# A change to a kernel

A Trainium2 kernel in raw Bass. Each change is traced through the code before it is run; then its result is given, and at the end why.

## The inputs

From the reference program:

~~~python
D_MODEL = 1024
BATCH = 1
SEQ = 512
DEPTH = 2
N_MIXERS = 2
N_POOL_GROUPS = 4
POOL_GROUP = D_MODEL // N_POOL_GROUPS
POOL_WINDOWS = (2, 4, 8, 16)
N_HEADS = 16
QK_NOPE = 64
QK_ROPE = 32
V_HEAD = 64
Q_LORA = D_MODEL // 4
KV_LORA = D_MODEL // 8
ROPE_THETA = 10000.0
D_FF = 11 * D_MODEL // 4
Q_BLOCK = 128
EPS = 1e-6
N_MOD = 9
N_POOL_LAYERS = (DEPTH + 1) // 2
N_MLA_LAYERS = DEPTH // 2
ATTN_SCALE = (QK_NOPE + QK_ROPE) ** -0.5
HEAD_DIM = 64
SB_HEADS = 8
SB_WIDTH = SB_HEADS * HEAD_DIM
NSA_HEADS = 8
NSA_KV_HEADS = 2
NSA_GROUP = NSA_HEADS // NSA_KV_HEADS
NSA_WIDTH = NSA_HEADS * HEAD_DIM
NSA_KV_WIDTH = NSA_KV_HEADS * HEAD_DIM
NSA_BRANCHES = 3
CMP_LEN = 32
CMP_STRIDE = 16
CMP_HIDDEN = 256
SEL_BLOCK = 64
SEL_TOP_N = 8
WINDOW = 512
NORM_EPS = 1e-6
FORCED_BONUS = 1e4
NEG_INF = -1e30
N_IN = 4 * SB_WIDTH + NSA_WIDTH + 6 * NSA_KV_WIDTH + NSA_BRANCHES * NSA_HEADS + NSA_WIDTH + 2 * D_MODEL
_drawn_inputs = setup_inputs
def setup_inputs(seed=0):
    out = dict(first_inputs(seed))
    for name, value in second_inputs(seed + 1).items():
        if name != "x":
            out[name + "_2"] = value
    return out
def setup_inputs(seed=0):
    import zlib
    import numpy as np
    out = dict(_drawn_inputs(seed))
    spreads = {}
    factors = {'pool_b': 3.956,
     'mla_q_norm': 6.183,
     'norm_g_2': 8.0,
     'q_norm_g_2': 8.0,
     'k_norm_g_2': 8.0,
     'cmp_pe_2': 8.0,
     'cmp_b1_2': 8.0}
    for name, (base, spread) in spreads.items():
        noise = np.random.default_rng([zlib.crc32(name.encode()), seed]).standard_normal(out[name].shape)
        drawn = base * np.exp(spread * noise) if base else spread * noise
        out[name] = __import__('jax').numpy.asarray(drawn.astype(out[name].dtype))
    for name, factor in factors.items():
        out[name] = (out[name] * factor).astype(out[name].dtype)
    return out
~~~

## The kernel

This version passes the check below. Parts that the changes do not touch are left out, as marked.

~~~python
from contextlib import ExitStack
import numpy as np
import concourse.bass as bass
from concourse import mybir
ALU = mybir.AluOpType
ACT = mybir.ActivationFunctionType
AXX = mybir.AxisListType.X
F32 = mybir.dt.float32
F32R = mybir.dt.float32r
I32 = mybir.dt.int32
P = 128
D = 1024
S = 512
NC = D // P
# ... lines 15 to 28 left out
        self.sem, self.values, self.planned, self.given = sem, {}, 0, 0
# ... lines 30 to 37 left out
    def at(self, label):
        return self.values[label]
    def give(self, instruction, label):
        self.given += 1
        assert self.values[label] == self.given, (label, self.values[label], self.given)
        instruction.then_inc(self.sem, 1)
# ... lines 44 to 46 left out
class Chain:
    def __init__(self, engine, sem):
        self.engine, self.sem, self.n = engine, sem, 0
    def link(self, instruction):
        instruction.then_inc(self.sem, 1)
        self.n += 1
    def sync(self):
        self.engine.wait_ge(self.sem, self.n)
    def step(self, instruction):
        self.link(instruction)
# ... lines 57 to 59 left out
        self.at, self.n = {}, 0
    def add(self, name, n):
        self.at[name] = self.n
# ... lines 63 to 69 left out
    return c
IDENT, ONES, ONES64, PERM32, PERM64 = range(5)
# ... lines 72 to 78 stand in the diff
        def at(name, shape, dt=F32):
            size = 4 * int(np.prod(shape[1:]))
# ... lines 81 to 87 stand in the diff
        sq_base = top[0]
        sq = at("sq", [P, 2, S])
# ... lines 90 to 95 left out
        tb = at("tb", [P, 2, S])
# ... lines 97 to 106 left out
        ident = at("ident", [P, P])
# ... lines 108 to 112 left out
        top[0] = h_base
        y_ffn = at("y_ffn", [P, NC, S])
        top[0] = h_base
        pt2_hi = at("pt2_hi", [P, 2, 4, S], F32R)
        pt2_lo = at("pt2_lo", [P, 2, 4, S], F32R)
        top[0] = region
        a_hi = at("a_hi", [P, NF, S], F32R)
        a_lo = at("a_lo", [P, NF, S], F32R)
        ada_first = nc.alloc_sbuf_tensor_at("ada_first", [P, 2 * NC, D], F32, offset=region)
        ada_raw = at("ada_raw", [P, 2, D])
        ada_acc = at("ada_acc", [P, D])
        top[0] = region
# ... lines 125 to 132 left out
        psum = ctx.enter_context(nc.psum_tensor("psum", [P, 8, S], F32))
        def sem(name):
            return ctx.enter_context(nc.semaphore(name))
        raw_loaded = [sem("raw_loaded%d" % i) for i in range(RAW)]
# ... lines 137 to 142 stand in the diff
        ada_used, ada_sum, mod_ready = sem("ada_used"), sem("ada_sum"), sem("mod_ready")
        preloaded = sem("preloaded")
# ... lines 145 to 160 left out
        scaled = Signal(sem("scaled"))
        part_hi = Signal(sem("part_hi"))
        h_ready = Signal(sem("h_ready"))
# ... lines 164 to 188 left out
        def plan_post(L):
            F = (L, "post")
# ... lines 191 to 245 left out
        def split_hi(act, u):
# ... lines 247 to 251 left out
            act.activation(w_hi[:, u % RING], raw[:, u % RAW], ACT.Copy).then_inc(hi_ready, 1)
        def split_lo(dve, u, early=False):
# ... lines 254 to 256 left out
            dve.tensor_tensor(w_lo[:, u % RING], raw[:, u % RAW], w_hi[:, u % RING].bitcast(F32),
                              ALU.subtract).then_inc(lo_ready, 1)
        def split_hi_loop(act, i, per, u, products):
            act.wait_ge(raw_loaded[u % RAW], i * (16 * per // RAW) + 16 * (u // RAW + 1))
            act.wait_ge(prod.sem, products)
            act.activation(w_hi[:, u % RING], raw[:, u % RAW], ACT.Copy).then_inc(hi_ready, 1)
        def split_lo_loop(dve, i, per, u):
# ... lines 264 to 266 left out
            dve.tensor_tensor(w_lo[:, u % RING], raw[:, u % RAW], w_hi[:, u % RING].bitcast(F32),
                              ALU.subtract).then_inc(lo_ready, 1)
        def low_gpsimd(pool, u, i=None):
            pool.wait_ge(hi_ready, u + 1 if i is None else i * RING + (u + 1))
            pool.tensor_tensor(w_lo[:, u % RING], raw[:, u % RAW], w_hi[:, u % RING].bitcast(F32),
                               ALU.subtract).then_inc(lo_ready, 1)
# ... lines 273 to 281 left out
        def three_passes(pe, dst, weights, moving, first=True, last=True, skip=False):
            n, total = 0, 3 * len(weights)
            for wi, mi in ((0, 0), (1, 0), (0, 1)):
                for w, m in zip(weights, moving):
                    mm = pe.matmul(dst, w[wi], m[mi], start=(first and n == 0),
                                   stop=(last and n == total - 1), skip_group_check=skip)
                    n += 1
            return mm
# ... lines 290 to 297 left out
        def dense_first(pe, L, u, g, units, lag=4):
            for k in range(NC + lag):
                if k < NC:
                    pe.wait_ge(h_ready.sem, h_ready.at((L, k)))
# ... lines 302 to 317 left out
        class Preload:
            count = 0
        def preload(act, function):
            if Preload.count:
                act.wait_ge(preloaded, Preload.count)
# ... lines 323 to 325 left out
        def column_sums(pe, squares, b, place, first=False):
# ... lines 327 to 362 left out
        def pre_act(act, L, shift=None, between=None):
            for c in range(NC):
                act.wait_ge(scaled.sem, scaled.at((L, c)))
# ... lines 366 to 372 left out
        def scale_dve(dve, L, c, columns):
            if c >= 2:
                dve.wait_ge(h_ready.sem, h_ready.at((L, c - 2)))
            scaled.give(dve.scalar_tensor_tensor(out=tb[:, c % 2], in0=X[:, c], scalar=columns[:, c:c + 1],
                                                 in1=psum[:, 5], op0=ALU.mult, op1=ALU.mult), (L, c))
        def low_dve(dve, L, c, shift):
            dve.wait_ge(part_hi.sem, part_hi.at((L, c)))
# ... lines 380 to 385 left out
        def column_dve(dve, own_order, to, gains, index, weight=1.0):
# ... lines 387 to 391 left out
        def pre_dve(dve, L, columns, shift=None):
# ... lines 393 to 398 left out
        def post_chunk_act(act, L, n, g, y, scale=1.0 / 32, bias=0.0):
            F = (L, "post")
# ... lines 401 to 415 left out
        def post_chunk_dve(dve, own_order, L, n, g, y):
            F = (L, "post")
            before = gathered.at(F)
# ... lines 419 to 427 left out
            if n:
                dve.wait_ge(gathered.sem, before + n)
# ... lines 430 to 444 left out
        def post_pe(pe, L):
            F = (L, "post")
# ... lines 447 to 468 left out
        def add_squares_gpsimd(pool, L):
            F = (L, "post")
# ... lines 471 to 478 left out
        def post_act(act, L, ahead):
            F = (L, "post")
# ... lines 481 to 488 left out
        def post_dve(dve, own_order, L, y, after, columns, shift, ahead):
            F = (L, "post")
# ... lines 491 to 591 left out
        def ffn_pe(pe, L, segments, j2):
# ... lines 593 to 617 left out
            for i in range(2):
                for n in range(4):
                    for m in range(3):
# ... lines 621 to 628 left out
                        three_passes(pe, bank(g1 + n), unit_blocks(u1 + 3 * n + m, range(len(ks))),
                                     chunks_of(a_hi, a_lo, ks), first=(m == 0),
                                     last=(m == 2)).then_inc(prod.sem, 1)
# ... lines 632 to 635 left out
        def ffn_act(act, L, shift, segments):
# ... lines 637 to 644 left out
            def pair(i, q):
# ... lines 646 to 657 left out
                dst = a_hi[:, q] if i is None else a_hi[:, bass.ds(i * 4 + q, 1), :].rearrange("p a n -> p (a n)")
                act.activation(dst, tb[:, s], ACT.Copy).then_inc(part_hi.sem, 1)
# ... lines 660 to 678 left out
        def ffn_dve(dve, own_order, L, gains, mods, segments, j2):
# ... lines 680 to 687 left out
            def pair(i, q, j, rows):
# ... lines 689 to 701 left out
                dve.tensor_tensor(tb[:, s], ta[:, s], bank(g0 + 2 * q + 1), ALU.mult).then_inc(evac.sem, 1)
                dve.wait_ge(part_hi.sem, step(4, p0 + q + 1))
                f = slice(q, q + 1) if i is None else bass.ds(i * 4 + q, 1)
                dve.tensor_tensor(a_lo[:, f, :].rearrange("p a n -> p (a n)"), tb[:, s],
                                  a_hi[:, f, :].bitcast(F32).rearrange("p a n -> p (a n)"),
                                  ALU.subtract).then_inc(evac.sem, 1)
# ... lines 708 to 730 left out
        def pool_pe(pe, L):
            u, g = own[L, "u"], own[L, "g"]
            for group in range(4):
# ... lines 734 to 736 left out
                pe.wait_ge(h_ready.sem, h_ready.at((L, 2 * group + 1)))
# ... lines 738 to 749 left out
            pe.wait_ge(h_ready.sem, h_ready.at((L, "band")))
# ... lines 751 to 772 left out
        def pool_act(act, L, before):
            act.wait_ge(x_ready.sem, x_ready.at((before, 0)))
# ... lines 775 to 786 left out
            act.wait_ge(scaled.sem, scaled.at((L, "columns")))
# ... lines 788 to 790 left out
        def pool_dve(dve, own_order, L):
# ... lines 792 to 796 left out
            dve.wait_ge(part_hi.sem, part_hi.at((L, "band")))
# ... lines 798 to 804 left out
            for n in range(8):
# ... lines 806 to 808 left out
                cols = slice(512 * pair, 512 * pair + 512)
# ... lines 810 to 814 left out
        def plan_softmax(L, A):
            for k in range(4 * A["tasks"]):
                for signal in (scores, peak, probs, probs_scaled, turned, turned_hi, turned_lo):
                    signal.plan((L, k))
        def softmax_pe(pe, L, A, extra):
            last = 4 * A["tasks"]
            def do_scores(k):
                if k >= last:
# ... lines 823 to 826 left out
                scores.give(A["scores"](pe, t, i, psum[:, 4 + k % 2, 0:A["width"](t, i)]), (L, k))
            def turn(k):
# ... lines 829 to 832 left out
                elif A["bank7"] != "mla" and k == 1:
                    pe.wait_ge(std_ready.sem, std_ready.at(A["bank7"]))
# ... lines 835 to 843 stand in the diff
            do_scores(0)
            do_scores(1)
            for k in range(last):
# ... lines 847 to 849 left out
                if k >= 4 and k % 4:
                    values_pe(pe, L, A, k // 4 - 1, A["parts"].get(k % 4, ()))
                extra(pe, "pe", k, 1)
            values_pe(pe, L, A, A["tasks"] - 1, range(3))
            extra(pe, "pe", last)
        def values_pe(pe, L, A, t, passes):
            g, first, final, dst = A["group"](t)
            if 0 in passes:
# ... lines 858 to 871 stand in the diff
        def softmax_act(act, L, A, extra):
            last = 4 * A["tasks"]
            def hi(k):
                t, i = divmod(k, 4)
                act.wait_ge(turned.sem, turned.at((L, k)))
                if i == 0 and t >= A["slots"]:
                    act.wait_ge(prod.sem, prod.at(("pv", L, t - A["slots"])))
                rows = A["rows"](t)
                n = -(-A["width"](t, i) // P)
                turned_hi.give(act.activation(
                    A["place"](0, t, rows, n, i),
                    psum[0:rows, 6 + k % 2, 0:n * P].rearrange("p (a n) -> p a n", n=P), ACT.Copy), (L, k))
            extra(act, "act", -1)
            for k in range(last):
                t, i = divmod(k, 4)
                w = A["width"](t, i)
                act.wait_ge(peak.sem, peak.at((L, k)))
                if k >= 2:
                    act.wait_ge(turned.sem, turned.at((L, k - 2)))
                probs.give(act.activation(A["p"][:, k % 2, 0:w], psum[:, 4 + k % 2, 0:w], ACT.Exp,
# ... lines 892 to 897 left out
            hi(last - 1)
            extra(act, "act", last)
        def softmax_dve(dve, order, L, A, extra):
            last = 4 * A["tasks"]
            def maximum(k):
                if k >= last:
# ... lines 904 to 943 left out
        turned = Signal(sem("turned"))
# ... lines 945 to 953 left out
        top[0] = region
# ... lines 955 to 969 left out
        top[0] = on_base
# ... lines 971 to 973 left out
        top[0] = sq_base
        kv_hi = at("kv_hi", [P, S], F32R)
        kv_lo = at("kv_lo", [P, S], F32R)
        top[0] = mla_end
# ... lines 978 to 1176 left out
        def mla_pe(pe, L):
# ... lines 1178 to 1190 left out
            pe.wait_ge(h_ready.sem, h_ready.at((L, "cq", 1)))
# ... lines 1192 to 1198 left out
            for r in range(4):
                pe.wait_ge(evac.sem, evac.at(("g", g + r)))
                if r:
                    pe.wait_ge(scaled.sem, scaled.at((L, "rot", r - 2 if r >= 2 else "k")))
# ... lines 1203 to 1206 left out
            pe.wait_ge(h_ready.sem, h_ready.at((L, "rot", 3)))
# ... lines 1208 to 1219 left out
        def split_value_act(act, label, src, hi, factor=1.0):
            act.wait_ge(scaled.sem, scaled.at(label))
            part_hi.give(act.activation(hi, src, ACT.Copy, scale=factor), label)
        def split_value_dve(dve, label, src, hi, lo):
            dve.wait_ge(part_hi.sem, part_hi.at(label))
            h_ready.give(dve.tensor_tensor(lo, src, hi.bitcast(F32), ALU.subtract), label)
        def mla_act(act, order, L):
# ... lines 1227 to 1249 left out
            act.wait_ge(scaled.sem, scaled.at((L, "rot", "k")))
# ... lines 1251 to 1274 left out
        def mla_dve(dve, order, L):
# ... lines 1276 to 1297 left out
            dve.wait_ge(part_hi.sem, part_hi.at((L, "rot", "k")))
# ... lines 1299 to 1306 left out
            def by_cosine(r):
                dve.wait_ge(evac.sem, evac.at(("g", g + r)))
                dve.wait_ge(h_ready.sem, h_ready.at((L, "rot", r - 2 if r >= 2 else "k")))
                order.link(dve.tensor_tensor(tb[:, r % 2], rotary(r), mrope[:, 0], ALU.mult))
            def by_sine(r):
                dve.wait_ge(sums.sem, sums.at((L, "rot", r)))
# ... lines 1313 to 1323 left out
            dve.wait_ge(part_hi.sem, part_hi.at((L, "zeros")))
# ... lines 1325 to 1336 left out
        top[0] = region
# ... lines 1338 to 1352 left out
        sb_t = nc.alloc_sbuf_tensor_at("sb_t", [P, SB_ALL], F32, offset=ta_base)
        sb_w = nc.alloc_sbuf_tensor_at("sb_w", [P, SB_ALL], F32, offset=sq_base)
        assert top[0] <= nc.sbuf_usable_end, (top[0], nc.sbuf_usable_end)
        top[0] = hybrid
        cload = at("cload", [P, NCONSTR, P])
        top[0] = hybrid
        nq_hi = at("nq_hi", [P, 4, S], F32R)
# ... lines 1360 to 1368 stand in the diff
        zb = at("zb", [P, 4, S])
        rope_base = top[0]
# ... lines 1371 to 1373 left out
        f_lo_base = top[0]
        f_lo = at("f_lo", [P, 992], F32R)
# ... lines 1376 to 1383 stand in the diff
        halves = at("halves", [P, 24])
        pn_base = top[0]
        pn = at("pn", [P, 2, S])
        pt_base = top[0]
# ... lines 1388 to 1394 stand in the diff
        inv_hi = shared("inv_hi", std_base, [P, S], F32R)
        inv_lo = shared("inv_lo", rstd_base, [P, S], F32R)
        pick = shared("pick", zb_base + 4 * S, [P, 12 * 64], F32R)
        nf = at("nf", [P, 6, S])
        zk = at("zk", [P, 2, 2, S // 2])
        top[0] = pt_base
# ... lines 1401 to 1403 left out
        ma_first = nc.alloc_sbuf_tensor_at("ma_first", [P, 4, S], F32, offset=ta_base)
        gate_b = nc.alloc_sbuf_tensor_at("gate_b", [P, NC, S], F32, offset=region)
        top[0] = rope_base
        pt1.append([at("pt1b_hi", [P, 13, P], F32R), at("pt1b_lo", [P, 13, P], F32R)])
        assert top[0] <= kc_base
        top[0] = mod_base
# ... lines 1410 to 1412 left out
        top[0] = pt_base
# ... lines 1414 to 1416 left out
        top[0] = after_q
        mg_hi = at("mg_hi", [P, NC, S], F32R)
        mg_lo_two = at("mg_lo_two", [P, 2, S], F32R)
        mg_lo_six = nc.alloc_sbuf_tensor_at("mg_lo_six", [P, 6, S], F32R, offset=rope_base)
# ... lines 1421 to 1436 left out
        for kind, _, _ in MERGE:
# ... lines 1438 to 1594 left out
        def stream_ready(before, c):
            if isinstance(before, tuple):
                return evac.sem, evac.at(("g", own[before, "after"] + c))
            return x_ready.sem, x_ready.at((before, c))
# ... lines 1599 to 1630 left out
        def sb_pe(pe, L):
# ... lines 1632 to 1649 left out
            def accumulate(m):
                pe.wait_ge(softplus.sem, softplus.at((L, m)))
                for j, q, b, at_ in sb_blocks(L, m):
                    for jj in range(j, 4):
                        dst = psum[:, b, at_ + (jj - j) * P:at_ + S - j * P]
# ... lines 1655 to 1721 left out
        def sb_dve(dve, order, L):
# ... lines 1723 to 1733 left out
            def split_weights(m):
# ... lines 1735 to 1739 left out
                weights_lo.give(dve.tensor_tensor(lo, w, hi.bitcast(F32), ALU.subtract), (L, m))
            def out(p, phase):
                g = own[L, "sbg", p]
                if phase == 0:
                    dve.wait_ge(prod.sem, prod.at(("g", g)))
                    if p:
                        dve.wait_ge(h_ready.sem, h_ready.at((L, "ya", p - 1)))
                    dve.wait_ge(value.sem, value.at((L, "za", p)))
                    evac.give(dve.tensor_tensor(rstd[:], bank(g), za[:, p], ALU.mult), ("g", g))
                else:
                    dve.wait_ge(part_hi.sem, part_hi.at((L, "ya", p)))
                    h_ready.give(dve.tensor_tensor(ya_lo[:, p], rstd[:], ya_hi[:, p].bitcast(F32),
                                                   ALU.subtract), (L, "ya", p))
# ... lines 1753 to 1761 left out
        def nsa_attention(l):
# ... lines 1763 to 1765 left out
            def run(pe, t, i, dst):
                c, side, b = parts(t)
# ... lines 1768 to 1778 stand in the diff
                                     start=False, stop=True, skip_group_check=True)
                return pe.matmul(dst, crr[:, R_IDENT], crr[:, R_NEG31, 32 * i:32 * i + 32],
                                 start=False, stop=True, skip_group_check=True)
# ... lines 1782 to 1788 stand in the diff
                if t >= 12:
                    pe.wait_ge(evac.sem, evac.at(("g", own[L, "ng", t // 6 - 2])))
            def gate(t, i):
                c, side, b = parts(t)
                g = 8 * (1, 2, 0)[b] + 4 * side + c
                return gt[:, i, g:g + 1]
            return {
# ... lines 1796 to 1798 left out
                "moving": lambda m, t, rows, j: pt1[t % 2][m][0:rows, 4 * j:3 * j + 4, :]
                .rearrange("p a n -> p (a n)"),
                "rows": lambda t: P if t % 3 < 2 else 32, "blocks": lambda t: 4 if t % 3 < 2 else 1,
                "start": lambda t, j: j * P, "values": values, "ident": ident[:],
# ... lines 1803 to 1814 left out
        def merge_pe(pe, L, k):
            for x in range(MERGE_STEP * k, MERGE_STEP * (k + 1)):
# ... lines 1817 to 1824 left out
                moving = ((ya_hi, ya_lo) if kind == "a" else (h_hi, h_lo))[mi][:, c]
# ... lines 1826 to 1831 left out
        def merge_act(act, L, k):
            for f in merge_ends(k - 1):
# ... lines 1834 to 1837 left out
                if kind == "ga":
                    if i >= 2:
                        act.wait_ge(filled.sem, filled.at((L, MERGE.index(("a", i - 2, unit - i % 2 - 1)))))
                    dst = sq[:, i % 2]
                else:
                    dst = gate_b[:, i]
# ... lines 1844 to 1855 left out
        def nsa_extra(L):
            def run(eng, who, k, phase=0):
# ... lines 1858 to 1880 left out
                if who == "act":
                    eng.wait_ge(evac.sem, evac.at(("g", g)))
                    part_hi.give(eng.activation(nq_hi[:, c], rstd[:], ACT.Copy), (L, "yb", c))
                    return
                for s in steps:
                    if s == 0:
                        eng.wait_ge(prod.sem, prod.at(("g", g)))
                        if c:
                            eng.wait_ge(h_ready.sem, h_ready.at((L, "yb", c - 1)))
                        eng.wait_ge(value.sem, value.at((L, "zb", c)))
                        evac.give(eng.tensor_tensor(rstd[:], sparse_out(c), zb[:, c], ALU.mult), ("g", g))
                    else:
                        eng.wait_ge(part_hi.sem, part_hi.at((L, "yb", c)))
                        h_ready.give(eng.tensor_tensor(nq_lo[:, c], rstd[:], nq_hi[:, c].bitcast(F32),
                                                       ALU.subtract), (L, "yb", c))
            return run
# ... lines 1897 to 1903 stand in the diff
            c = col.at["k_norm_2"] + 3 * l + (1, 2, 0)[n - 4]
            return par[:, c:c + 1]
        def item_act(act, l, n):
# ... lines 1907 to 1909 left out
                act.wait_ge(sums.sem, sums.at((L, "rot", n - 2)))
            act.activation(sq[:, n % 2], bank(g), ACT.Square)
            sq_ready.give(act.activation(item(n)[0], bank(g), ACT.Copy, scale=item_gain(l, n)), (L, "n", n))
        def item_pe(pe, L, n):
# ... lines 1914 to 1918 left out
            sums.give(pe.matmul(psum[:, 4 + n % 2], crf[:, 1], item(n)[0], start=True, stop=True), (L, "rot", n))
        def item_cosine_dve(dve, l, n):
            L, g = ("hy", l), own[("hy", l), "gb"] + B_Q + n
            dve.wait_ge(sq_ready.sem, sq_ready.at((L, "n", n)))
            evac.give(dve.scalar_tensor_tensor(out=item(n)[1], in0=bank(g), scalar=item_gain(l, n), in1=rcos[:, 0:S],
                                               op0=ALU.mult, op1=ALU.mult), ("g", g))
        def item_sine_dve(dve, order, L, n):
            dve.wait_ge(sums.sem, sums.at((L, "rot", n)))
            turned_in.give(dve.tensor_tensor(tb[:, n % 2], psum[:, 4 + n % 2], rsin[:, 0:S], ALU.mult), (L, n))
            dve.wait_ge(turned_in.sem, turned_in.at((L, n)))
            order.link(dve.tensor_tensor(item(n)[1], item(n)[1], tb[:, n % 2], ALU.add))
        def roots_act(act, L):
            act.wait_ge(sums.sem, sums.at((L, "rot", ITEMS - 1)))
            std_ready.give(act.activation(std[0:2 * ITEMS], psum[0:2 * ITEMS, 7], ACT.Sqrt, scale=1.0 / 64,
                                          bias=eps[0:2 * ITEMS, 0:1]), (L, "n"))
        def inverses_act(act, L):
            act.wait_ge(rstd_ready.sem, rstd_ready.at((L, "n")))
            part_hi.give(act.activation(inv_hi[0:2 * ITEMS], rstd[0:2 * ITEMS], ACT.Copy), (L, "inv"))
        def inverses_dve(dve, L):
            dve.wait_ge(std_ready.sem, std_ready.at((L, "n")))
            rstd_ready.give(dve.reciprocal(rstd[0:2 * ITEMS], std[0:2 * ITEMS]), (L, "n"))
            dve.wait_ge(part_hi.sem, part_hi.at((L, "inv")))
            h_ready.give(dve.tensor_tensor(inv_lo[0:2 * ITEMS], rstd[0:2 * ITEMS],
                                           inv_hi[0:2 * ITEMS].bitcast(F32), ALU.subtract), (L, "inv"))
        def item_spread_pe(pe, L, n):
            if n >= 2:
                pe.wait_ge(scaled.sem, scaled.at((L, "rot", n - 2)))
            rows = pick[0:2 * ITEMS, P * n:P * n + P]
            pe.matmul(psum[:, 6 + n % 2], rows, inv_hi[0:2 * ITEMS], start=True, stop=False)
            spread.give(pe.matmul(psum[:, 6 + n % 2], rows, inv_lo[0:2 * ITEMS], start=False, stop=True),
                        (L, "n", n))
# ... lines 1950 to 1959 stand in the diff
            act.wait_ge(evac.sem, evac.at(("g", own[L, "gb"] + G_W[0])))
            sq_ready.give(act.activation(sq[:, 0, 0:32], kcf[:], ACT.Square), (L, "n", 6))
# ... lines 1962 to 1968 left out
        def key_rotate_pe(pe, L):
            pe.wait_ge(scaled.sem, scaled.at((L, "xn", 6)))
            sums.give(pe.matmul(psum[:, 6, 0:32], crf[:, 1], tb[:, 1, KEY["x"]], start=True, stop=True), (L, "rot", 6))
        def key_norm_dve(dve, l):
# ... lines 1973 to 1976 left out
            scaled.give(dve.scalar_tensor_tensor(out=tb[:, 1, KEY["x"]], in0=kcf[:], scalar=item_gain(l, 6),
                                                 in1=rstd[:, 0:32], op0=ALU.mult, op1=ALU.mult), (L, "xn", 6))
        def key_rotate_dve(dve, order, L):
            dst, scratch = tb[:, 1, KEY["turned"]], tb[:, 1, KEY["scratch"]]
            dve.wait_ge(scaled.sem, scaled.at((L, "xn", 6)))
            order.step(dve.tensor_tensor(dst, tb[:, 1, KEY["x"]], rcos[:, S:S + 32], ALU.mult))
            dve.wait_ge(sums.sem, sums.at((L, "rot", 6)))
# ... lines 1984 to 1992 stand in the diff
            u, g = own[L, "ua"], own[L, "ga"]
            if l == 1:
# ... lines 1995 to 2002 left out
            if l == 0:
                pe.wait_ge(part_hi.sem, part_hi.at("crr"))
# ... lines 2005 to 2014 left out
            def hidden(kv, m):
                to = g + G_H[kv]
                if m == 0:
                    pe.wait_ge(h_ready.sem, h_ready.at((L, "f", kv)))
# ... lines 2019 to 2050 left out
            pe.wait_ge(h_ready.sem, h_ready.at((L, "inv")))
# ... lines 2052 to 2075 left out
            pe.wait_ge(h_ready.sem, h_ready.at((L, "rot", ITEMS - 1)))
            softmax_pe(pe, L, attention, nsa_extra(L))
            u, g = own[L, "uc"], own[L, "gc"]
            pe.wait_ge(h_ready.sem, h_ready.at((L, "yb", 3)))
            pe.wait_ge(gated.sem, gated.at((L, len(MERGE) - 1)))
            for n in range(NC):
                pe.wait_ge(lo_ready, u + n // 2 + 1)
                free_bank(pe, g + n)
                mm = three_passes(pe, bank(g + n), unit_blocks(u + n // 2, range(4 * (n % 2), 4 * (n % 2) + 4)),
                                  chunks_of(nq_hi, nq_lo, range(4)))
# ... lines 2086 to 2089 left out
            for k in range(NC):
                pe.wait_ge(h_ready.sem, h_ready.at((L, "mg", k)))
                mm = three_passes(pe, bank(g), unit_blocks(u, [k]), [(mg_hi[:, k], mg_lo(k))],
                                  first=(k == 0), last=(k == NC - 1))
            prod.give(mm, ("u", u))
            free_bank(pe, g + 1)
            for n in range(1, NC):
                pe.wait_ge(lo_ready, u + n + 1)
                mm = three_passes(pe, bank(g + n), unit_blocks(u + n, range(NC)),
# ... lines 2099 to 2102 left out
        def hybrid_act(act, order, l, before):
            L = ("hy", l)
            attention = nsa_attention(l)
            u, g = own[L, "ua"], own[L, "ga"]
            if l == 1:
                full_act(act, L, [(X[:, c], stream_ready(before, c)) for c in range(NC)])
# ... lines 2109 to 2114 stand in the diff
                act.dma_start(cload[:].rearrange("p a n -> p (a n)"), constsr).then_inc(stage_loaded, 16)
            if l == 0:
                act.wait_ge(stage_loaded, own[L, "loaded0"])
                part_hi.give(act.activation(crr[:], cload[:], ACT.Copy), "crr")
# ... lines 2119 to 2124 left out
            for t in range(4):
                act.wait_ge(prod.sem, prod.at(("g", g + 8 + t)))
                evac_hi.give(act.activation(
                    va_hi[:, t, :, 0:3:2, :], bank(g + 8 + t).rearrange("p (a b n) -> p a b n", a=4, b=2),
                    ACT.Copy), g + 8 + t)
# ... lines 2130 to 2137 left out
            act.dma_start(posi[:], pos).then_inc(stage_loaded, 16)
            act.dma_start(w2s[:], w2[l]).then_inc(stage_loaded, 16)
            act.dma_start(rc[:], rope_cst).then_inc(stage_loaded, 16)
            def trig(k):
                act.wait_ge(scaled.sem, scaled.at((L, "angle", k)))
                value.give(act.activation((rsin, rcos)[k][:], flat((tb, sq)[k], TAB), ACT.Sin), (L, "trig", k))
# ... lines 2144 to 2180 left out
            for t in range(4):
                act.wait_ge(prod.sem, prod.at(("g", g + G_N + t)))
                evac_hi.give(act.activation(
                    nv_hi[:, t, :, 0:3:2, :],
                    bank(g + G_N + t)[:, 0:256].rearrange("p (a b n) -> p a b n", a=2, b=2), ACT.Copy), g + G_N + t)
# ... lines 2186 to 2214 left out
            act.wait_ge(scaled.sem, scaled.at((L, "vc")))
            evac_hi.give(act.activation(vc_hi[0:NCMP, 0:3:2, :],
# ... lines 2217 to 2222 stand in the diff
                    split_hi(act, u + n // 2 + LEAD)
                split_value_act(act, (L, "mg", n), sq[:, n % 2], mg_hi[:, n], 0.5)
# ... lines 2225 to 2228 left out
        def tables_dve(dve, order, L):
# ... lines 2230 to 2233 left out
            order.link(dve.tensor_scalar(a[:, S + 31:S + 32], t[:, 31:32], 1.0 / 32, None, ALU.mult))
# ... lines 2235 to 2242 left out
            for k in range(2):
                r = flat((tb, sq)[k], TAB)
                order.step(dve.tensor_scalar(t, a, 1 / two_pi, 0.25 * k, ALU.mult, ALU.add))
                order.step(dve.tensor_scalar(t, t, magic, None, ALU.add))
                order.step(dve.tensor_scalar(t, t, magic, None, ALU.subtract))
# ... lines 2248 to 2252 left out
                scaled.give(dve.tensor_scalar(r, r, 3.1415925, -3.1415925, ALU.min, ALU.max), (L, "angle", k))
            dve.wait_ge(value.sem, value.at((L, "trig", 1)))
            order.step(dve.tensor_scalar(rsin[:], rsin[:], rc[:, 1:2], None, ALU.mult))
        def hybrid_dve(dve, order, l):
# ... lines 2257 to 2263 left out
            order.link(dve.memset(va_hi[:, :, :, 1, :].bitcast(F32), 0.0))
            order.step(dve.memset(va_lo[:, :, :, 1, :].bitcast(F32), 0.0))
            for c in range(8):
                split_lo(dve, u + c + LEAD)
                hi, lo = ((ya_hi, ya_lo) if c < 4 else (ka_hi, ka_lo))
# ... lines 2269 to 2274 stand in the diff
                    va_lo[:, t, :, 0:3:2, :], bank(g + 8 + t).rearrange("p (a b n) -> p a b n", a=4, b=2),
                    va_hi[:, t, :, 0:3:2, :].bitcast(F32), ALU.subtract), ("g", g + 8 + t))
# ... lines 2277 to 2281 left out
            u, g = own[L, "ub"], own[L, "gb"]
            order.link(dve.memset(nv_hi[:, :, :, 1, :].bitcast(F32), 0.0))
# ... lines 2284 to 2289 stand in the diff
            order.link(dve.memset(halves[64:128, 11:12], 1.0))
            c = col.at["q_norm_2"] + l
            order.link(dve.tensor_scalar(qgain[:], par[:, c:c + 1], 0.125, None, ALU.mult))
            order.sync()
            tables_dve(dve, order, L)
            for kv in range(2):
                dve.wait_ge(prod.sem, prod.at(("g", g + kv)))
                for side in range(2):
                    for odd in range(2):
                        op = dve.tensor_copy(zk[64 * odd:64 * odd + 64, kv, side],
                                             bank(g + kv)[64 * side:64 * side + 64, odd:S:2])
                        if side + odd < 2:
                            order.link(op)
                evac.give(op, ("g", g + kv))
            for kv in range(2):
                pe_col = col.at["cmp_pe"] + 32 * l + 16 * kv
                dve.wait_ge(evac.sem, evac.at(("g", g + kv)))
                for side in range(2):
                    for a in range(2):
                        blocks_of = zk[:, kv, side].rearrange("p (j b) -> p b j", b=8)[:, :, a:a + 31]
                        dst = f_sum[kv][:].rearrange("p (q s j) -> p q s j", q=16, s=2)[:, 8 * a:8 * a + 8, side]
                        op = dve.tensor_tensor(dst, blocks_of,
                                               par[:, pe_col + 8 * a:pe_col + 8 * a + 8].unsqueeze(2).broadcast_to((P, 8, 31)),
                                               ALU.add)
                        if side == 1 and a == 1:
                            scaled.give(op, (L, "f", kv))
                        else:
                            order.link(op)
            for kv in range(2):
                split_value_dve(dve, (L, "f", kv), f_sum[kv][:], (f_hi, f1_hi)[kv][:], (f_lo, f1_lo)[kv][:])
# ... lines 2320 to 2326 left out
            for t in range(4):
                dve.wait_ge(evac_hi.sem, evac_hi.at(g + G_N + t))
                order.link(dve.tensor_tensor(
                    nv_lo[:, t, :, 0:3:2, :],
                    bank(g + G_N + t)[:, 0:256].rearrange("p (a b n) -> p a b n", a=2, b=2),
                    nv_hi[:, t, :, 0:3:2, :].bitcast(F32), ALU.subtract))
# ... lines 2333 to 2335 left out
                evac.give(dve.tensor_copy(zb[:, n], bank(g + G_Z[n])), ("g", g + G_Z[n]))
            def scale_pair(first):
# ... lines 2338 to 2344 stand in the diff
            def hidden_turned(kv):
                dve.wait_ge(prod.sem, prod.at(("g", g + G_T[kv])))
# ... lines 2347 to 2349 left out
            for t in range(4):
                op = dve.tensor_scalar(gt[:, t, 0:8], gt[:, t, 0:8], rc[:, 2 + t:3 + t], None, ALU.mult)
                if t < 3:
                    order.link(op)
                else:
                    scaled.give(op, (L, "gates"))
# ... lines 2356 to 2371 left out
            evac.give(dve.tensor_tensor(
                vc_lo[0:NCMP, 0:3:2, :], bank(g + G_W[1])[0:NCMP, 0:P].rearrange("p (a n) -> p a n", a=2),
                vc_hi[0:NCMP, 0:3:2, :].bitcast(F32), ALU.subtract), ("g", g + G_W[1]))
            dve.wait_ge(scaled.sem, scaled.at((L, "gates")))
            softmax_dve(dve, order, L, attention, nsa_extra(L))
            g = own[L, "gc"]
            def merge_lo(n):
                dve.wait_ge(part_hi.sem, part_hi.at((L, "mg", n)))
                h_ready.give(dve.scalar_tensor_tensor(out=mg_lo(n), in0=sq[:, n % 2], scalar=0.5,
                                                      in1=mg_hi[:, n].bitcast(F32), op0=ALU.mult,
                                                      op1=ALU.subtract), (L, "mg", n))
            for n in range(NC):
                dve.wait_ge(prod.sem, prod.at(("g", g + n)))
                if n >= 2:
                    dve.wait_ge(h_ready.sem, h_ready.at((L, "mg", n - 2)))
# ... lines 2387 to 2390 left out
                    merge_lo(n - 1)
                dve.wait_ge(evac.sem, evac.at(("g", g + n)))
# ... lines 2393 to 2398 stand in the diff
                evac.give(dve.tensor_tensor(X[:, n], X[:, n], bank(g + n), ALU.add), ("g", g + n))
        value.plan("silu_c")
# ... lines 2401 to 2408 left out
        last = ("hy", 1)
        assert cur.u == NU, (cur.u, NU)
# ... lines 2411 to 2415 left out
        def _(sp):
            sp.dma_start(par[:], params).then_inc(small_loaded, 16)
            sp.dma_start(ones[:], consts[:, ONES * P:(ONES + 1) * P]).then_inc(small_loaded, 16)
            sp.dma_start(ident[:], consts[:, IDENT * P:(IDENT + 1) * P]).then_inc(small_loaded, 16)
# ... lines 2420 to 2422 left out
            for u in range(RAW):
                sp.dma_start(raw[:, u], stream[u]).then_inc(raw_loaded[u], 16)
            with sp.Fori(0, (NU - RAW) // RAW) as i:
                for k in range(RAW):
                    sp.wait_ge(lo_ready, i * RAW + (k + 1))
                    sp.dma_start(raw[:, k], stream[bass.ds(i * RAW + (k + RAW), 1)]
                                 .rearrange("a p n -> p (a n)")).then_inc(raw_loaded[k], 16)
            if NU % RAW:
                sp.wait_ge(lo_ready, NU - RAW)
                sp.dma_start(raw[:, (NU - 1) % RAW], stream[NU - 1]).then_inc(raw_loaded[(NU - 1) % RAW], 16)
            for c in range(NC):
                sp.wait_ge(*stream_ready(last, c))
                sp.dma_start(out[:, c], X[:, c]).then_inc(stored, 16)
# ... lines 2436 to 2468 left out
        def _(act):
            order = Chain(act, act_own)
            act.dma_start(X[:], xT).then_inc(x_loaded, 16)
# ... lines 2472 to 2553 left out
def constants():
# ... lines 2555 to 2572 left out
    pos = np.arange(S)
    windows = np.zeros((4, S, S + 2 * EDGE), f)
    for g, w in enumerate((2, 4, 8, 16)):
        first, end = np.maximum(pos - w // 2, 0), np.minimum(pos + w // 2, S)
# ... lines 2577 to 2592 left out
def kernel(x, c, ada_w, ada_b, norm_g, ffn_w_in, ffn_w_out, pool_w, pool_b, pool_scale, mla_w_in,
# ... lines 2594 to 2613 left out
        first = units(np.stack([gate, up], 1))
# ... lines 2615 to 2625 left out
    stream = np.concatenate(stages)
# ... lines 2627 to 2636 left out
    inputs = {"stream": stream, "ada": ada, "xT": xT, "params": params}
    inputs.update(tables)
    inputs["pos"] = np.broadcast_to(a_(positions_2), (P, S))
    w2 = a_(cmp_w2_2).reshape(2, 2, 2, P, 64)
    gap = np.zeros((2, 2, P, 64), f)
    inputs["w2"] = np.concatenate([gap, w2[:, 0], gap, w2[:, 1]], -1).transpose(0, 2, 1, 3)
    nc = bacc.Bacc("TRN2", target_bir_lowering=False, num_devices=1)
    arrays, aps = {}, {}
    for name, v in inputs.items():
        arrays[name + "_in"] = np.ascontiguousarray(v)
# ... lines 2647 to 2652 stand in the diff
~~~

## The check

Each version is built for the chip and then run in the instruction-level simulator with its race detector on. The run must end, and the outputs must be finite and agree with the reference within bounds. A version can fail by a data race, a semaphore race, a deadlock, NaN or inf, wrong values, a read of memory that it has not written, or a refusal by the build. The simulator fills memory that was never written with NaN and refuses most reads of bytes that still belong to an earlier tile.

## Change 1, to the kernel above

~~~diff
--- before.py
+++ after.py
@@ -72,7 +72,7 @@
 R_IDENT, R_CAUSAL, R_STRICT_T, R_NEGTRI, R_NEGONES, R_NEG31 = range(6)
 NCONSTR = 6
 def kernel_program(nc, stream, ada, xT, params, consts, constsr, pool_band, mla_rope, rope_cst,
-                   pos, w2, out, NU):
+                   pos, w2, held, out, NU):
     col = param_columns()
     with ExitStack() as ctx:
         top = [(nc.sbuf_base + 63) // 64 * 64]
@@ -81,7 +81,10 @@
             made = nc.alloc_sbuf_tensor_at(name, shape, dt, offset=top[0])
             top[0] += (size + 31) // 32 * 32
             return made
+        x_base = top[0]
         X = at("X", [P, NC, S])
+        keys_hi = nc.alloc_sbuf_tensor_at("keys_hi", [P, 2, 2, S], F32R, offset=x_base)
+        keys_lo = nc.alloc_sbuf_tensor_at("keys_lo", [P, 2, 2, S], F32R, offset=x_base + 16 * S)
         raw = at("raw", [P, RAW, UNIT])
         w_hi = at("w_hi", [P, RING, UNIT], F32R)
         w_lo = at("w_lo", [P, RING, UNIT], F32R)
@@ -137,6 +140,7 @@
         ada_loaded = [sem("ada_loaded%d" % i) for i in range(2)]
         small_loaded = sem("small_loaded")
         x_loaded = sem("x_loaded")
+        x_held, x_back = sem("x_held"), sem("x_back")
         first_loaded = [sem("first_loaded%d" % i) for i in range(4)]
         stage_loaded = sem("stage_loaded")
         hi_ready, lo_ready = sem("hi_ready"), sem("lo_ready")
@@ -835,9 +839,8 @@
                 w = A["width"](t, i)
                 n = -(-w // P)
                 for b in range(n):
-                    m = min(P, w - b * P)
-                    mm = pe.transpose(psum[0:m, 6 + k % 2, b * P:b * P + P],
-                                      A["p"][:, k % 2, b * P:b * P + m], A["ident"])
+                    mm = pe.transpose(psum[:, 6 + k % 2, b * P:b * P + P],
+                                      A["p"][:, k % 2, b * P:b * P + P], A["ident"])
                 turned.give(mm, (L, k))
             if A["bank7"] != "mla":
                 extra(pe, "pe", -1)
@@ -858,14 +861,13 @@
                 pe.wait_ge(turned_lo.sem, turned_lo.at((L, 4 * t + 3)))
                 if first:
                     A["free"](pe, g, t)
-            rows = A["rows"](t)
             n = A["blocks"](t)
             for n_pass in passes:
                 wi, mi = ((0, 0), (1, 0), (0, 1))[n_pass]
                 for j in range(n):
                     q, count = A["start"](t, j), n * n_pass + j
                     mm = pe.matmul(dst[:, q:S], A["values"](t, j)[wi],
-                                   A["moving"](mi, t, rows, j), start=(first and count == 0),
+                                   A["moving"](mi, t, P, j), start=(first and count == 0),
                                    stop=(final and count == 3 * n - 1), skip_group_check=True)
             if 2 in passes:
                 prod.give(mm, ("pv", L, t))
@@ -1360,9 +1362,10 @@
         q_lo_base = top[0]
         nq_lo = at("nq_lo", [P, 4, S], F32R)
         after_q = top[0]
-        nk_hi = at("nk_hi", [P, 2, S], F32R)
-        k_lo_base = top[0]
-        nk_lo = at("nk_lo", [P, 2, S], F32R)
+        rotated_k = at("rotated_k", [P, 2, S])
+        kc_hi = at("kc_hi", [P, 2, 32], F32R)
+        kc_lo = at("kc_lo", [P, 2, 32], F32R)
+        top[0] += 4 * (2 * S - 4 * 32)
         nv_hi = at("nv_hi", [P, 4, 2, 3, 64], F32R)
         nv_lo = at("nv_lo", [P, 4, 2, 3, 64], F32R)
         zb_base = top[0]
@@ -1376,8 +1379,6 @@
         hid = at("hid", [P, 2, 62])
         w2s = at("w2s", [P, 2, 256])
         kc_base = top[0]
-        kc_hi = at("kc_hi", [P, 32], F32R)
-        kc_lo = at("kc_lo", [P, 32], F32R)
         vc_hi = at("vc_hi", [P, 3, 64], F32R)
         vc_lo = at("vc_lo", [P, 3, 64], F32R)
         rc = at("rc", [P, 6])
@@ -1388,7 +1389,6 @@
         def shared(name, tile, shape, dt=F32):
             return nc.alloc_sbuf_tensor_at(name, shape, dt, offset=tile)
         rotated_q = shared("rotated_q", q_lo_base, [P, 4, S])
-        rotated_k = shared("rotated_k", k_lo_base, [P, 2, S])
         f_sum = [shared("f_sum0", f_lo_base, [P, 992]), shared("f_sum1", pn_base, [P, 992])]
         f1_hi = shared("f1_hi", ta_base, [P, 992], F32R)
         f1_lo = shared("f1_lo", pn_base, [P, 992], F32R)
@@ -1768,11 +1768,11 @@
                 if t == 2 and i == 0:
                     pe.wait_ge(h_ready.sem, h_ready.at((L, "rot", 6)))
                     pe.wait_ge(evac.sem, evac.at(("g", own[L, "gb"] + G_W[1])))
-                rows, q = slice(64 * side, 64 * side + 64), slice(i * P, (i + 1) * P)
+                q = slice(i * P, (i + 1) * P)
                 w = (i + 1) * P if b < 2 else 32
-                moving = ((nk_hi[rows, b, 0:w], nk_lo[rows, b, 0:w]) if b < 2 else
-                          (kc_hi[rows, :], kc_lo[rows, :]))
-                three_passes(pe, dst, [(nq_hi[rows, c, q], nq_lo[rows, c, q])], [moving], last=False,
+                moving = ((keys_hi[:, side, b, 0:w], keys_lo[:, side, b, 0:w]) if b < 2 else
+                          (kc_hi[:, side], kc_lo[:, side]))
+                three_passes(pe, dst, [(nq_hi[:, c, q], nq_lo[:, c, q])], [moving], last=False,
                              skip=True)
                 if b < 2:
                     return pe.matmul(dst[:, i * P:(i + 1) * P], crr[:, R_IDENT], crr[:, R_CAUSAL],
@@ -1782,7 +1782,7 @@
             def values(t, j):
                 c, side, b = parts(t)
                 pick = ((lambda v: v[:, j, b, side:side + 2, :]) if b < 2 else
-                        (lambda v: v[0:32, side:side + 2, :]))
+                        (lambda v: v[:, side:side + 2, :]))
                 pair = (nv_hi, nv_lo) if b < 2 else (vc_hi, vc_lo)
                 return tuple(pick(v).rearrange("p a n -> p (a n)") for v in pair)
             def free(pe, g, t):
@@ -1897,7 +1897,7 @@
         def item(n):
             if n < 4:
                 return nf[:, n], rotated_q[:, n], nq_hi[:, n], nq_lo[:, n]
-            return nf[:, n], rotated_k[:, n - 4], nk_hi[:, n - 4], nk_lo[:, n - 4]
+            return nf[:, n], rotated_k[:, n - 4], None, None
         def item_gain(l, n):
             if n < 4:
                 return qgain[:]
@@ -1950,10 +1950,29 @@
         def item_scale_dve(dve, order, L, n):
             dve.wait_ge(spread.sem, spread.at((L, "n", n)))
             scaled.give(dve.tensor_tensor(item(n)[1], item(n)[1], psum[:, 6 + n % 2], ALU.mult), (L, "rot", n))
+        SIDES = ((slice(0, 64), 0), (slice(64, 128), 1))
         def item_hi_act(act, L, n):
-            split_value_act(act, (L, "rot", n), item(n)[1], item(n)[2])
-        def item_lo_dve(dve, L, n):
-            split_value_dve(dve, (L, "rot", n), item(n)[1], item(n)[2], item(n)[3])
+            if n < 4:
+                split_value_act(act, (L, "rot", n), item(n)[1], item(n)[2])
+                return
+            act.wait_ge(scaled.sem, scaled.at((L, "rot", n)))
+            for rows, side in SIDES:
+                op = act.activation(keys_hi[rows, side, n - 4], rotated_k[rows, n - 4], ACT.Copy)
+            part_hi.give(op, (L, "rot", n))
+        def item_lo_dve(dve, order, L, n):
+            if n < 4:
+                split_value_dve(dve, (L, "rot", n), item(n)[1], item(n)[2], item(n)[3])
+                return
+            dve.wait_ge(part_hi.sem, part_hi.at((L, "rot", n)))
+            for rows, side in SIDES:
+                op = dve.tensor_tensor(keys_lo[rows, side, n - 4], rotated_k[rows, n - 4],
+                                       keys_hi[rows, side, n - 4].bitcast(F32), ALU.subtract)
+            h_ready.give(op, (L, "rot", n))
+        def key_zeros_dve(dve, order, l):
+            dve.wait_ge(x_held, 16 * (l + 1))
+            for rows, side in SIDES:
+                for tile in (keys_hi, keys_lo):
+                    order.link(dve.memset(tile[rows, 1 - side].bitcast(F32), 0.0))
         KEY = {"x": slice(0, 32), "turned": slice(32, 64), "scratch": slice(64, 96)}
         def key_square_act(act, l):
             L = ("hy", l)
@@ -1984,9 +2003,16 @@
             order.step(dve.tensor_tensor(scratch, psum[:, 6, 0:32], rsin[:, S:S + 32], ALU.mult))
             scaled.give(dve.tensor_tensor(dst, dst, scratch, ALU.add), (L, "rot", 6))
         def key_hi_act(act, L):
-            split_value_act(act, (L, "rot", 6), tb[:, 1, KEY["turned"]], kc_hi[:])
+            act.wait_ge(scaled.sem, scaled.at((L, "rot", 6)))
+            for rows, side in SIDES:
+                op = act.activation(kc_hi[rows, side], tb[rows, 1, KEY["turned"]], ACT.Copy)
+            part_hi.give(op, (L, "rot", 6))
         def key_lo_dve(dve, L):
-            split_value_dve(dve, (L, "rot", 6), tb[:, 1, KEY["turned"]], kc_hi[:], kc_lo[:])
+            dve.wait_ge(part_hi.sem, part_hi.at((L, "rot", 6)))
+            for rows, side in SIDES:
+                op = dve.tensor_tensor(kc_lo[rows, side], tb[rows, 1, KEY["turned"]], kc_hi[rows, side].bitcast(F32),
+                                       ALU.subtract)
+            h_ready.give(op, (L, "rot", 6))
         def hybrid_pe(pe, l):
             L = ("hy", l)
             attention = nsa_attention(l)
@@ -2109,6 +2135,8 @@
                 split_hi(act, u + 2)
                 split_hi(act, u + 3)
             pre_act(act, L)
+            act.wait_ge(*stream_ready(before, NC - 1))
+            act.dma_start(held, X[:]).then_inc(x_held, 16)
             if l == 0:
                 for k, c in enumerate((ONES64, PERM64)):
                     act.dma_start(crf[:, k], consts[:, c * P:(c + 1) * P]).then_inc(stage_loaded, 16)
@@ -2217,6 +2245,7 @@
                                         bank(g + G_W[1])[0:NCMP, 0:P].rearrange("p (a n) -> p a n", a=2),
                                         ACT.Copy), g + G_W[1])
             softmax_act(act, L, attention, nsa_extra(L))
+            act.dma_start(X[:], held).then_inc(x_back, 16)
             u = own[L, "uc"]
             for n in range(NC):
                 if n % 2 == 0:
@@ -2269,6 +2298,7 @@
                 evac_split_dve(dve, g + c, hi[:, c % 4], lo[:, c % 4], 0.125 if c < 4 else 1.0)
             for m in range(4):
                 split_lo(dve, u + 8 + m + LEAD)
+            key_zeros_dve(dve, order, l)
             for t in range(4):
                 dve.wait_ge(evac_hi.sem, evac_hi.at(g + 8 + t))
                 evac.give(dve.tensor_tensor(
@@ -2284,6 +2314,8 @@
             order.link(dve.memset(nv_lo[:, :, :, 1, :].bitcast(F32), 0.0))
             order.link(dve.memset(kcf[:], 0.0))
             order.link(dve.memset(vc_lo[:].bitcast(F32), 0.0))
+            order.link(dve.memset(kc_hi[:].bitcast(F32), 0.0))
+            order.link(dve.memset(kc_lo[:].bitcast(F32), 0.0))
             scaled.give(dve.memset(vc_hi[:].bitcast(F32), 0.0), (L, "vc"))
             order.step(dve.memset(halves[:], 0.0))
             order.link(dve.memset(halves[0:64, 10:11], 1.0))
@@ -2338,7 +2370,7 @@
                 for n in (first, first + 1):
                     item_scale_dve(dve, order, L, n)
                 for n in (first, first + 1):
-                    item_lo_dve(dve, L, n)
+                    item_lo_dve(dve, order, L, n)
             def hidden_out(kv):
                 dve.wait_ge(prod.sem, prod.at(("g", g + G_H[kv])))
                 evac.give(dve.tensor_copy(tb[0:62, 0, 0:256], bank(g + G_H[kv])[0:62, 0:256]), ("g", g + G_H[kv]))
@@ -2393,6 +2425,7 @@
                 scaled.give(dve.tensor_tensor(m, m, merged_a(n), ALU.add), (L, "mg", n))
             merge_lo(NC - 1)
             u, g = own[L, "ud"], own[L, "gd"]
+            dve.wait_ge(x_back, 16 * (l + 1))
             for n in range(NC):
                 split_lo(dve, u + n + LEAD)
                 dve.wait_ge(prod.sem, prod.at(("g", g + n)))
@@ -2647,6 +2680,7 @@
         aps[name] = nc.dram_tensor(name + "_in", v.shape, mybir.dt.from_np(v.dtype),
                                    kind="ExternalInput").ap()
     out = nc.dram_tensor("out_x", (P, NC, S), F32, kind="ExternalOutput").ap()
-    kernel_program(nc, out=out, NU=len(stream), **aps)
+    held = nc.dram_tensor("x_held", (P, NC, S), F32, kind="Internal").ap()
+    kernel_program(nc, held=held, out=out, NU=len(stream), **aps)
     r = run_bass_kernel_spmd(nc, [arrays], core_ids=[0])
     return r.results[0]["out_x"].transpose(2, 1, 0).reshape(1, S, D)
~~~

### Trace

1. The diff in order.
   - A DRAM tensor `held` is added.
   - `keys_hi` and `keys_lo` alias X.
   - Semaphores `x_held` and `x_back` are added.
   - Softmax transposes always take 128 columns and write 128 PSUM rows (banks 6, 7).
   - Value matmuls contract P rows.
   - `nk_hi`/`nk_lo` give way to `rotated_k`, two-sided `kc_hi`/`kc_lo` and a pad; the old `kc` slots and the `rotated_k` alias go.
   - Scores contract 128 rows against side-separated keys; `vc` is read on all rows.
   - Key splits write per side, and `key_zeros_dve` is added.
   - ACT saves X after `pre_act` and restores it after softmax.
   - DVE waits `x_back` before the residual add.

2. Space. X holds 8·512·4 = 16384 bytes per partition. `keys_hi` holds 2·2·512·4 = 8192, and `keys_lo` starts at `x_base + 16 * S` = +8192, so both end exactly at X's end. Below `after_q`, the old pair took 4096 + 4096. The new layout is 4096 (`rotated_k`) + 256 + 256 + 4·(1024 − 128) = 3584, which is 8192 again. `nv_hi` does not move. Removing the old `kc` pair only shrinks what follows `kc_base`, and the pt1b assert ends at an unmoved `kc_base`.

3. Could the save read X too early? ACT executes `act.wait_ge(*stream_ready(before, NC - 1))` before `act.dma_start(held, X[:])`. That label is the last chunk's, given by DVE, a strict FIFO by the Trainium skill's TensorE page, so chunks 0 to 6 are written too. Other readers of X do not matter to a read.

4. Could the key writes hit X while the save is in flight? DVE's first writes are the memsets, behind `dve.wait_ge(x_held, 16 * (l + 1))`: 16 at l = 0, 32 at l = 1. Only one save is in flight at a time, so the full increment means that all data was read and stored, as the Trainium skill's DMA page states. ACT's `keys_hi` write waits `scaled` (L,"rot",n), which DVE gives after that wait. `scale_dve` reads of X finished before the save, since `pre_act` waits `scaled` for every c. Every printed path is ordered.

5. Does the new DVE wait close a cycle? The save needs `pre_act` and the previous stream. DVE performs `pre_dve` and its first splits before `key_zeros_dve`. ACT issues the save before the `va_hi` evacuations that DVE needs next. Neither depends on the memsets, so the wait is met.

6. Key content. Memsets zero rows 0:64 of side 1 and rows 64:128 of side 0, for both b and both tiles. The splits write rows 0:64 of side 0 and 64:128 of side 1 at b = n − 4, for n = 4, 5. The union is all 128 rows × 2 × 2 × 512, so no leftover X data is read. A score for side 0 multiplies q rows 64:128 by zero, and `nq_hi`/`nq_lo` were written on all 128 rows. The sum equals the old 64-row product.

7. Does PE see the zeros and the first of the two split operations? The memsets are linked, and `order.sync()` before `tables_dve` waits for them, long before h_ready (L,"rot",5), for which PE waits. The first split op has no increment, but ACT and DVE are strict FIFO and the second op gives the signal. The same form orders `sq` in `item_act`, where the Square is published by the following give. DVE's two inputs share a start quadrant: 0 and 0, then 64 and 64.

8. Compressed keys. `kc_hi` and `kc_lo` are memset whole, then synced. `key_hi_act` and `key_lo_dve` fill own-side rows, leaving the other half zero. PE waits h_ready (L,"rot",6) at t = 2, i = 0. At l = 1 the memset overwrites bytes that `mg_hi` covered in l = 0. `mg_hi` (16384 bytes from `after_q`) also covers `nv_hi`, whose memset stands at the same point, and DVE reached it after the evacuations of l = 0's last matmuls. It holds.

9. Transposes at width 32: k = 8, slot 0, reads `pn` columns 0:128, of which only 0:32 are fresh. Columns 32:128 were written at k = 6 (t = 1, i = 2, w = 384). k = 9 takes slot 1 from k = 7 (w = 512). At k = 10, 11 the stale columns still stand. For later groups, t = 5 follows t = 4 in the same way; the last, t = 23, follows t = 22. They are initialised, finite probabilities. ACT's next write to a slot waits `turned` for k − 2, so the wider read is covered.

10. PSUM rows 32:128 of bank 6 or 7 are now also written at those k. The evacuations read rows 0:32, and their ordering already spans the bank from full-width tasks. No new bank neighbour appears in the printed lines.

11. Value matmuls with P rows: for t = 2, `pt1[0]` blocks 0:4, rows 32:128 are stale. With block index 3j + i, t = 0 filled blocks 0 to 3 on 128 rows. For t = 5, slot 1 was filled by t = 3; for t = 23, slot 1 by t = 21. Each t with t % 3 == 2 finds t − 2, a full-width task, so this is never NaN. The matching `vc` rows are zero: both tiles are memset whole, and only `[0:NCMP]` with columns 0:3:2 is rewritten. Slot row 31 is masked as before. The extra product is finite × 0.

12. For MLA, `rows` is not printed. Its transposes and the P argument leave its result the same if its widths are multiples of 128, which the causal blocks suggest, though those are NSA's, not MLA's; the deciding lines are left out.

13. Does the restore overwrite keys still being read? `hi(last - 1)` waits `turned` of the last k, which PE issues after all scores. Matmuls complete in program order, so every key read is done. DVE and ACT key writes precede those scores. `held` was fully written, as x_held reached ACT through DVE's `scaled`.

14. The residual: `dve.wait_ge(x_back, 16 * (l + 1))` precedes `tensor_tensor(X[:, n], X[:, n], ...)`. SP's output and the next layer's ACT wait on evac after it. The l = 1 save into `held` follows the l = 0 restore through x_back and evac. The merge reads `ya`, `h` and `sq` in the printed lines, not X.

15. Hardware legality: the DMA on the ACT queue is an ordinary HWDGE copy of 128 rows; transposes are 128×128; the matmul free size stays at most 512. The name `x_held` serves both a semaphore and a DRAM tensor; nothing printed makes them one namespace.

16. Weighing: no printed access is left unordered, and no unwritten byte is met. The riskiest access is the key memset over X, closed by `dve.wait_ge(x_held, 16 * (l + 1))`, with its mirror closed by the x_back wait. The remaining doubt lies in the omitted MLA rows and any unprinted X reader. The forecast is a pass.

Verdict before the run: it passes the check (chance of passing: 84 in 100).

### Result

The version passed the check. It also gave the right result on a Trainium2 chip.

## Why change 1 passed

A near version read memory that it had not written, or went out of bounds:

~~~text
RuntimeError: Attempt to read data for sbuf tensor zb_128 (id: 85) accessed memory that's potentially conflicting with
  - mg_lo_two_164 (line 81, 
~~~

From that version to this one:

~~~diff
--- before.py
+++ after.py
@@ -1364,4 +1364,7 @@
         after_q = top[0]
         rotated_k = at("rotated_k", [P, 2, S])
+        kc_hi = at("kc_hi", [P, 2, 32], F32R)
+        kc_lo = at("kc_lo", [P, 2, 32], F32R)
+        top[0] += 4 * (2 * S - 4 * 32)
         nv_hi = at("nv_hi", [P, 4, 2, 3, 64], F32R)
         nv_lo = at("nv_lo", [P, 4, 2, 3, 64], F32R)
@@ -1377,6 +1380,4 @@
         w2s = at("w2s", [P, 2, 256])
         kc_base = top[0]
-        kc_hi = at("kc_hi", [P, 2, 32], F32R)
-        kc_lo = at("kc_lo", [P, 2, 32], F32R)
         vc_hi = at("vc_hi", [P, 3, 64], F32R)
         vc_lo = at("vc_lo", [P, 3, 64], F32R)
~~~

It holds because the key tiles' removal does not move what lies behind them. The kernel places `mg_hi` at `after_q`: 8·512·4 = 16384 bytes per partition. `mg_lo_two` follows at offsets 16384 to 20480.

In this version `rotated_k` takes 4096 bytes, `kc_hi` and `kc_lo` 256 each, and `top[0] += 4 * (2 * S - 4 * 32)` adds 3584, in all 8192, as the old `nk_hi`/`nk_lo` pair did. With `nv_hi` and `nv_lo` at 6144 each, `zb` starts at 20480, exactly where `mg_lo_two` ends.

The near version had only `rotated_k` there. Its `zb` started at 4096 + 12288 = 16384, so `zb[:, 0:2]` shared all 4096 bytes of `mg_lo_two`. The message names that pair, `zb_128` and `mg_lo_two_164`. The added lines restore the missing 4096 bytes. Which read of `zb`, and in which layer, the cut message does not show.

The deciding rule is the checker's: it refuses most reads of bytes that still belong to another tile. It comes from the stated check and the message; the offsets come from the code. What the near version would do on a chip was not run.

The larger risk by design, the key tiles over X, is closed by the full-count waits on `x_held` and `x_back` and, for the restore over the keys, by ACT's wait on `turned` of the last k (step 13).

The trace in hindsight. The forecast was right. Step 2 decided the part that the near version got wrong: its sum, 4096 + 256 + 256 + 3584 = 8192, recounts correctly and gives "`nv_hi` does not move". It did not carry the sum on to `zb` and `mg_lo_two`, which meet at offset 20480, so step 16 named the X alias as riskiest and left this boundary unmentioned. No step's conclusion is false, but one clause of step 2 is: of the two aliases only `keys_lo` ends at X's end, while `keys_hi` ends at +8192, where `keys_lo` starts. Step 11's "Slot row 31 is masked as before" and step 12's "which the causal blocks suggest" rest on left-out lines or a guess. Step 15's doubt over the name `x_held`, and step 16's doubts over the MLA rows and an unprinted reader of X, are settled by the two passes as far as these runs go.

To carry over. When a change shrinks or removes tiles in a hand-laid SBUF region, recompute the start of each later tile and compare it with every tile placed from the same base through a reset `top[0]`, not only with the upper limit.
